# A change to a kernel

A Trainium2 kernel in raw Bass. Each change is traced through the code before it is run; then its result is given, and at the end why.

## The inputs

From the reference program:

~~~python
D_MODEL = 1024
BATCH = 1
SEQ = 512
DEPTH = 1
HGRN_KDIM = 128
HGRN_VDIM = 128
HGRN_HEADS = D_MODEL // HGRN_KDIM
HGRN_WIDTH = HGRN_HEADS * HGRN_KDIM
GLA_CHUNK = 64
SG_CHUNK = 128
SG_GROUP_CH = 128
SG_GROUPS = D_MODEL // SG_GROUP_CH
SG_WIDTH = SG_GROUPS * SG_GROUP_CH
IN_SPLITS = (HGRN_WIDTH, HGRN_WIDTH, HGRN_WIDTH, HGRN_WIDTH, HGRN_WIDTH,
             SG_WIDTH, SG_WIDTH, SG_WIDTH, D_MODEL, D_MODEL)
IN_WIDTH = 5 * HGRN_WIDTH + 3 * SG_WIDTH + 2 * D_MODEL
RMS_EPS = 1e-6
LN_EPS = 1e-5
LB_FLOOR = 1e-20
DEPTH_2 = 2
GRID_W = 64
CTX_LEN = 256
N_MIXERS = 2
BLK = 128
WINDOW = 128
ROPE_BASE = 10000.0
EPS = 1e-6
NEG_INF = -1e30
A_HEADS = 16
A_KV_HEADS = 4
A_GROUP = A_HEADS // A_KV_HEADS
A_HEAD_DIM = 64
A_WIDTH = A_HEADS * A_HEAD_DIM
A_KV_WIDTH = A_KV_HEADS * A_HEAD_DIM
A_IN = A_WIDTH + 2 * A_KV_WIDTH + A_WIDTH
B_HEADS = 16
B_NOPE = 64
B_ROPE = 32
B_V = 64
B_Q_RANK = 256
B_KV_RANK = 128
B_WIDTH = B_HEADS * B_V
_drawn_inputs = setup_inputs
def setup_inputs(seed=0):
    out = dict(first_inputs(seed))
    for name, value in second_inputs(seed + 1).items():
        if name != "x":
            out[name + "_2"] = value
    return out
def setup_inputs(seed=0):
    import zlib
    import numpy as np
    out = dict(_drawn_inputs(seed))
    spreads = {}
    factors = {'gnorm_w': 3.68,
     'ln_w': 5.623,
     'ln_b': 8.0,
     'b_s': 3.073,
     'norm_g_0_2': 8.0,
     'ada_b_0_2': 3.962,
     'a_sinks_0_2': 8.0,
     'norm_g_1_2': 8.0,
     'ada_b_1_2': 5.299,
     'b_q_norm_1_2': 8.0,
     'b_kv_norm_1_2': 8.0}
    for name, (base, spread) in spreads.items():
        noise = np.random.default_rng([zlib.crc32(name.encode()), seed]).standard_normal(out[name].shape)
        drawn = base * np.exp(spread * noise) if base else spread * noise
        out[name] = __import__('jax').numpy.asarray(drawn.astype(out[name].dtype))
    for name, factor in factors.items():
        out[name] = (out[name] * factor).astype(out[name].dtype)
    return out
~~~

## The kernel

This version passes the check below. Parts that the changes do not touch are left out, as marked.

~~~python
import concourse.bass as bass
from concourse import mybir
from contextlib import ExitStack
F32 = mybir.dt.float32
F32R = mybir.dt.float32r
U8 = mybir.dt.uint8
ACT = mybir.ActivationFunctionType
ALU = mybir.AluOpType
AX = mybir.AxisListType
P = 128
D = 1024
KT = D // P
S = 512
NT = S // P
C = 256
HEADS = 8
PAIRS = HEADS // 2
GCH = 8
STRIP = 256
RMS_EPS = 1e-6
LN_EPS = 1e-5
# ... lines 22 to 30 stand in the diff
B_QK = B_NOPE + B_ROPE
ALL = C + S
NC = C // P
BLK = 128
NEG_INF = -1e30
EPS = 1e-6
class Phase:
    def __init__(self, before, iters, strips, counted=True):
        self.iters, self.strips = iters, strips
        self.split = [i for i, s in enumerate(strips) if s != "ada"]
        self.n0 = before.n0 + before.iters * len(before.strips) if before else 0
# ... lines 42 to 46 left out
        self.last = before.strips[-2:] if before else ()
# ... lines 48 to 55 left out
    def j(self, s):
        return sum(i < s and i not in self.split for i in range(len(self.strips)))
    def a(self, it, s):
        m = len(self.strips) - len(self.split)
        return m * it + (self.a0 + sum(i < s and i not in self.split for i in range(len(self.strips))))
def block_kernel(nc, t):
    ctx = ExitStack()
    with ctx:
        place = {"at": (nc.sbuf_base + 63) // 64 * 64}
        def at(name, shape, dtype, offset):
            return nc.alloc_sbuf_tensor_at(name, shape, dtype, offset=offset)
        def region(nbytes):
            start = place["at"]
            place["at"] += (nbytes + 31) // 32 * 32
            assert place["at"] <= nc.sbuf_usable_end, place["at"] - nc.sbuf_usable_end
            return start
        KB = 1024
        r_raw, r_w = region(16 * KB), region(32 * KB)
        r_h, r_ya, r_yb = region(32 * KB), region(32 * KB), region(32 * KB)
# ... lines 75 to 102 left out
        r_s = region(20 * KB)
# ... lines 104 to 115 left out
        ident = at("ident", [P, P], F32, region(512))
# ... lines 117 to 129 left out
        sin_a = at("sin_a", [P, S], F32, r_s + 18 * KB)
        mask_a = at("mask_a", [P, C + 3 * BLK], F32, r_s + 16 * KB)
        q_sk = [at(f"q_sk{n}", [P, A_GROUP, ALL], F32R, r_h + 12 * KB * n) for n in range(2)]
        kh_sk = [at(f"kh_sk{n}", [P, ALL], F32R, r_yb + 6 * KB * n) for n in range(2)]
        kl_sk = [at(f"kl_sk{n}", [P, ALL], F32R, r_yb + 6 * KB * n + 3 * KB) for n in range(2)]
        PROB = C + 3 * BLK
        prob = [at(f"prob{n}", [P, PROB], F32, b + 4 * PROB * i) for n, (b, i) in enumerate(
            [(r_h + 24 * KB, 0), (r_h + 24 * KB, 1), (r_h + 24 * KB, 2), (r_w + 8 * KB, 0), (r_w + 8 * KB, 1),
             (r_w + 8 * KB, 2), (r_w + 24 * KB, 0), (r_w + 24 * KB, 1)])]
        pT = [at(f"pT{n}", [P, S], F32, r_tmp + 2 * KB * n) for n in range(4)]
# ... lines 140 to 146 stand in the diff
        o_gated = [at(f"o_gated{n}", [P, 2, P], F32, r_ya + 30 * KB + KB * n) for n in range(2)]
        sink_neg = at("sink_neg", [P, A_HEADS], F32, r_w + 31 * KB + 512)
        a_hi6 = at("a_hi6", [P, 6, ALL], F32R, r_yb + 12 * KB)
# ... lines 150 to 187 left out
        lb_raw = at("lb_raw", [P, 2, HEADS], F32, region(64))
        lb_exp = at("lb_exp", [P, 2, HEADS], F32, region(64))
        lb_sum = at("lb_sum", [P, 2, HEADS], F32, region(64))
        lb_soft = at("lb_soft", [P, 2, HEADS], F32, region(64))
        lb = at("lb", [P, 2, HEADS], F32, region(64))
        lb_floor = at("lb_floor", [P, 2, HEADS], F32, region(64))
        lb_rest = at("lb_rest", [P, 2, HEADS], F32, region(64))
# ... lines 195 to 201 stand in the diff
        sink8 = at("sink8", [P, A_HEADS], F32, region(64))
        mods = at("mods", [P, 2, KT], F32, region(64))
        a_small = at("a_small", [P, 2, 8], F32, region(64))
        ps = ctx.enter_context(nc.psum_tensor("ps", [P, 8, S], F32))
        def sem(name):
            return ctx.enter_context(nc.semaphore(name))
        s_raw = [sem("s_raw0"), sem("s_raw1")]
        s_hi = sem("s_hi")
# ... lines 210 to 216 stand in the diff
        s_const = sem("s_const")
        s_ones = sem("s_ones")
        s_vt = sem("s_vt")
        s_setup = sem("s_setup")
# ... lines 221 to 280 left out
        s_aqh = sem("s_aqh")
        s_aql = sem("s_aql")
# ... lines 283 to 289 stand in the diff
        s_apl = sem("s_apl")
# ... lines 291 to 296 stand in the diff
        s_arow = sem("s_arow")
        s_agh = sem("s_agh")
# ... lines 299 to 320 left out
        IN = {n: i * D for i, n in enumerate(
# ... lines 322 to 327 left out
        heads = Phase(None, PAIRS, HEAD_STRIPS)
        gates = Phase(heads, GCH // 2, GATE_STRIPS)
        merge = Phase(gates, KT // 2, MERGE_STRIPS)
# ... lines 331 to 368 left out
        def _(sp):
            sp.dma_start(x_tok[:, :, :], t["x"][0, :, :].rearrange("(n p) d -> p n d", p=P)).then_inc(s_x, 16)
            sp.dma_start(ident[:, :], t["ident"]).then_inc(s_const, 16)
# ... lines 372 to 377 left out
            def load(ph, it, s, src):
                n = ph.n(it, s)
                if s >= 2 or ph.last or not (isinstance(it, int) and it == 0):
# ... lines 381 to 383 left out
                    if kinds[0] == "ada":
                        sp.wait_ge(s_ada, ph.a(it, s) - (2 - splits) + 1)
                    else:
                        sp.wait_ge(s_lo, ph.k(it, s) - splits + 1)
                for dst, part in src:
                    sp.dma_start(dst, part).then_inc(s_raw[s % 2], 16 * (2 // len(src)))
            def heads_it(it):
                for s, kind in enumerate(HEAD_STRIPS):
# ... lines 392 to 394 left out
                    src = (ada0 if kind == "ada" else w_in)[:, :, bass.ds(c, STRIP)]
# ... lines 396 to 414 left out
            def merge_it(it):
                c, ca = it * STRIP, 2 * it * STRIP
                for s, kind in enumerate(MERGE_STRIPS):
                    if kind == "ada":
                        src = ada1[:, :, bass.ds(ca + (4 + merge.j(s)) * STRIP, STRIP)]
                    elif kind in ("ma", "mb"):
                        src = w_in[:, :, bass.ds(c + IN[kind], STRIP)]
                    else:
                        src = (wpa if kind == "pa" else wpb)[:, :, bass.ds(c, STRIP)]
# ... lines 424 to 439 left out
            sp.dma_start(sink8[:, :], t["a_sinks_0_2"].partition_broadcast(P)).then_inc(s_taba, 16)
# ... lines 441 to 450 left out
            sp.dma_start(mask_a[:, :], t["mask_a"]).then_inc(s_mska, 16)
# ... lines 452 to 455 left out
            for g in range(1, A_KV):
                for half in range(2):
                    low, up_ = slice(half * A_HD, (half + 1) * A_HD), slice((1 - half) * A_HD, (2 - half) * A_HD)
                    sp.wait_ge(s_aql, 2 * (g - 1) + half + 1)
                    dst = q_sk[g % 2][:, :, :].rearrange("p (m h) s -> p m h s", h=2)[up_, :, half, :]
                    sp.dma_start(dst.bitcast(F32), q_all[low, 2 * g:2 * g + 2, :]).then_inc(s_aqd, 16)
# ... lines 462 to 482 left out
        def _(act):
            def hi(ph, it, s, used=None):
# ... lines 485 to 490 left out
                nc.scalar.activation(w_hi[:, ph.w(s), :], raw[:, s % 2, :], ACT.Copy).then_inc(s_hi, 1)
            act.wait_ge(s_lbx, 1)
            nc.scalar.activation(lb_exp[:, :, :], lb_raw[:, :, :], ACT.Exp).then_inc(s_lbx, 1)
            for k in range(KT):
                act.wait_ge(s_xt, k + 1)
                nc.scalar.activation(xT[:, k, :], ps[:, k % 2, :], ACT.Copy).then_inc(s_xe, 1)
# ... lines 497 to 500 left out
            hi(heads, 0, 0)
            act.wait_ge(s_ms, 1)
            nc.scalar.activation(tmp[:, 3, :], tmp[:, 2, :], ACT.Sqrt).then_inc(s_rs, 1)
            for k in range(KT):
                act.wait_ge(s_h, k + 1)
                nc.scalar.activation(h_hi[:, k, :], tmp[:, k % 2, :], ACT.Copy).then_inc(s_hh, 1)
# ... lines 507 to 519 stand in the diff
                        hi(heads, it, heads.split[x + 1])
                    else:
                        hi(heads, it + 1, 0)
                    for j in range(2):
# ... lines 524 to 526 left out
                        act.wait_ge(s_proj, heads.t(it, s) + j + 1)
                        bank, a, b = ps[:, j, :], tmp[:, 2 * j, :], tmp[:, 2 * j + 1, :]
                        if kind != "i" and not (first and s == 0):
                            act.wait_ge(s_free, heads.t(it, s) + j - 1)
                        if kind == "v":
                            nc.scalar.activation(a, bank, ACT.Square).then_inc(s_sig, 1)
                            act.wait_ge(s_pre, 2 * it + j + 1)
                            nc.scalar.activation(a, b, ACT.Sigmoid).then_inc(s_sig, 1)
                        elif kind in ("ff", "fb"):
                            nc.scalar.activation(a, bank, ACT.Sigmoid)
# ... lines 537 to 542 stand in the diff
                    act.wait_ge(s_y, g + 1)
                    nc.scalar.activation(kf[:, :, :], kf_new[:, :, :], ACT.Copy)
                    nc.scalar.activation(kb[:, :, :], kb_new[:, :, :], ACT.Copy).then_inc(s_kcopy, 1)
                    act.wait_ge(s_gla, 12 * g + 1)
                    nc.scalar.activation(a_diag[:, :, :, :].rearrange("p h n s -> p (h n s)"),
                                         ps[:, 2:4, :].rearrange("p a s -> p (a s)"), ACT.Copy).then_inc(s_gcp_act, 1)
                if tt == 7:
                    act.wait_ge(s_gla, 12 * g + 9)
                    nc.scalar.activation(a_128[:, :, :, :].rearrange("p h n s -> p (h n s)"),
                                         ps[:, 2:4, :].rearrange("p a s -> p (a s)"), ACT.Copy).then_inc(s_gcp_act, 1)
                if tt == 8:
                    act.wait_ge(s_gla, 12 * g + 10)
                    nc.scalar.activation(a_256[:, :, :, :].rearrange("p h n s -> p (h n s)"),
                                         ps[:, 2:6, :].rearrange("p a s -> p (a s)"), ACT.Copy).then_inc(s_gcp_act, 1)
# ... lines 557 to 560 left out
                    act.wait_ge(s_gms, g + 1)
                    nc.scalar.activation(qb[:, :, :], kf[:, :, :], ACT.Sqrt).then_inc(s_grs, 1)
# ... lines 563 to 571 stand in the diff
            g_last = PAIRS - 1
            for g in range(GCH):
                it, s = g // 2, 2 * (g % 2)
                for j in range(2):
# ... lines 576 to 586 left out
                    if tt >= 12:
                        act.wait_ge(s_y, PAIRS + 1)
                        for k in (2 * (tt - 12), 2 * (tt - 12) + 1):
                            nc.scalar.activation(ya_hi[:, k, :], y_a[:, k, :], ACT.Copy).then_inc(s_yah, 1)
                    act.wait_ge(s_proj, gates.t(it, s) + j + 1)
                    if j == 0:
                        act.wait_ge(s_free, gates.t(it, s) - 1)
                        nc.scalar.activation(tmp[:, 0, :], ps[:, 0, :], ACT.Square).then_inc(s_sigg, 1)
                        act.wait_ge(s_preg, g + 1)
                        nc.scalar.activation(tmp[:, 0, :], tmp[:, 1, :], ACT.Sigmoid).then_inc(s_sigg, 1)
# ... lines 597 to 608 stand in the diff
                        hi(merge, it, merge.split[x + 1])
                    else:
                        hi(merge, it + 1, 0)
                    if kind in ("ma", "mb"):
                        for j in range(2):
# ... lines 614 to 619 stand in the diff
            act.wait_ge(s_proj, outs.t0)
            for k in range(KT):
                act.wait_ge(s_m, k // 2 + 1)
                nc.scalar.activation(h_hi[:, k, :], merged[:, k, :], ACT.Copy).then_inc(s_mh, 1)
            act.wait_ge(s_yal, KT)
            for k in range(KT):
                act.wait_ge(s_xt, KT + k + 1)
                nc.scalar.activation(xT[:, k, :], ps[:, 2 + k % 4, :], ACT.Copy).then_inc(s_xe, 1)
# ... lines 628 to 630 left out
            for k in range(KT):
                act.wait_ge(s_ct, k + 1)
                nc.scalar.activation(xcT[:, k, :], ps[:, 6 + k % 2, 0:C], ACT.Copy).then_inc(s_ctx, 1)
# ... lines 634 to 653 left out
            def parts(hi_of):
                for k, (dst, src) in enumerate(hi_of):
                    cnt["h"] += 1
                    act.wait_ge(s_nh, cnt["h"])
                    nc.scalar.activation(dst, src, ACT.Copy).then_inc(s_nhh, 1)
# ... lines 659 to 695 left out
            def exps(u, x, prob, src, scale, small):
                act.wait_ge(s_neg, u + 1)
                n = src.shape[-1]
                nc.scalar.activation(prob[:, x % 2, 0:n], src, ACT.Exp, bias=small[:, x % 2, 1:2], scale=scale,
                                     accum_out=small[:, x % 2, 2:3]).then_inc(s_exp, 1)
            def turned(u, x, n, pT):
# ... lines 702 to 705 left out
                nc.scalar.activation(pT[:, x % 2, 0:w], ps[:, 4, 0:w], ACT.Copy).then_inc(s_cpa, 1)
            def a_stage(g, piece):
                if piece == 0:
                    if g >= 2:
                        act.wait_ge(s_asc, 4 * (NC + NT) * (g - 1))
                    nc.scalar.activation(kh_sk[g % 2][:, :], k_all[:, g, :], ACT.Copy).then_inc(s_akh, 1)
                else:
                    half = piece - 1
                    heads_of = q_sk[g % 2][:, :, :].rearrange("p (m h) s -> p m h s", h=2)
                    r = slice(half * A_HD, (half + 1) * A_HD)
# ... lines 716 to 724 stand in the diff
                if c >= 4:
                    act.wait_ge(s_apv, c - 3)
                nc.scalar.activation(pT[c % 4][:, :], ps[:, 4, :], ACT.Copy).then_inc(s_aph, 1)
            def a_split(g):
                act.wait_ge(s_akl, A_KV)
                act.wait_ge(s_aout, (NC + NT) * (g + 1))
                for k in (2 * g, 2 * g + 1):
                    nc.scalar.activation(a_hi(k), q_all[:, k, :], ACT.Copy).then_inc(s_agh, 1)
# ... lines 733 to 735 left out
            for x in range(A_QUADS + 1):
# ... lines 737 to 742 left out
                if x < A_QUADS:
                    u = 4 * x
                    act.wait_ge(s_asum, x + 1)
                    nc.scalar.activation(e_sink[:, u:u + 4], e_sink[:, u:u + 4], ACT.Exp).then_inc(s_asink, 1)
# ... lines 747 to 752 left out
            act.wait_ge(s_atr, FIRST[A_QUADS])
# ... lines 754 to 798 left out
            for k in range(KT):
                cnt["h"] += 1
                act.wait_ge(s_nh, cnt["h"])
                nc.scalar.activation(ya_hi[:, k, :], pair(k)[:, 0:S], ACT.Copy).then_inc(s_nhh, 1)
# ... lines 803 to 806 left out
            for n in range(NT):
                for h in range(2):
                    x = 2 * n + h
                    act.wait_ge(s_ft, x + 1)
                    nc.scalar.activation(out_tok[:, n, h * S:(h + 1) * S], ps[:, 4 + x % 2, :], ACT.Copy).then_inc(s_fe, 1)
        @block.gpsimd
        def _(pool):
            def lo(ph, it, s):
# ... lines 815 to 820 stand in the diff
                pool.wait_ge(s_hh, k + 1)
                nc.gpsimd.tensor_tensor(h_lo[:, k, :], tmp[:, k % 2, :], h_hi[:, k, :].bitcast(F32),
                                        ALU.subtract).then_inc(s_hl, 1)
            for s in heads.split[1:]:
                lo(heads, 0, s)
            with pool.Fori(1, PAIRS) as it:
                for s in heads.split:
                    lo(heads, it, s)
            lo(gates, 0, 0)
            pool.wait_ge(s_lnp, 48)
            for n in range(NT):
# ... lines 832 to 834 left out
                nc.gpsimd.tensor_tensor(vs[:, n, :], vs[:, n, :], ln_b_all[:, :], ALU.add).then_inc(s_vs, 1)
# ... lines 836 to 862 left out
            def low(parts):
# ... lines 864 to 888 left out
                                        ALU.subtract).then_inc(s_akl, 1)
            def q_low(g, half):
# ... lines 891 to 897 stand in the diff
                last.then_inc(s_aql, 1)
            def a_spread(x):
# ... lines 900 to 905 stand in the diff
                nc.gpsimd.tensor_copy(r_bc[x % 2][:, :, :], r_inv[:, 4 * x:4 * x + 4].unsqueeze(2).to_broadcast([P, A_GROUP, A_HD])).then_inc(s_abc, 1)
            def a_split(g):
# ... lines 908 to 916 stand in the diff
                        k_low(g + 1)
                    elif i <= 2:
                        q_low(g + 1, i - 1)
                elif 1 <= i <= 3:
# ... lines 921 to 945 left out
        def _(dve):
            v = nc.vector
            chain = {"n": 0}
            def link(ins):
                chain["n"] = chain["n"] + 1
                ins.then_inc(s_dve, 1)
                dve.wait_ge(s_dve, chain["n"])
# ... lines 953 to 961 left out
            link(v.tensor_tensor(lb[:, :, :], lb_soft[:, :, :], lb_soft[:, :, :], ALU.subtract))
            link(v.tensor_scalar(lb_floor[:, :, :], lb[:, :, :], LB_FLOOR, None, ALU.max))
            link(v.tensor_scalar(lb_rest[:, :, :], lb[:, :, :], -1.0, 1.0, ALU.mult, ALU.add))
            dve.wait_ge(s_sqm, KT)
            link(v.tensor_scalar(tmp[:, 3, :], ps[:, 2, :], 1.0 / D, RMS_EPS, ALU.mult, ALU.add))
            v.reciprocal(tmp[:, 2, :], tmp[:, 3, :]).then_inc(s_ms, 1)
            dve.wait_ge(s_rs, 1)
            for k in range(KT):
                if k >= 2:
                    dve.wait_ge(s_hl, k - 1)
# ... lines 972 to 979 stand in the diff
                v.tensor_tensor(qf[:, :, :], q_new[:, :, :], f_f[:, :, :], ALU.mult)
                v.tensor_tensor(qb[:, :, :], q_new[:, :, :], f_b[:, :, :], ALU.mult).then_inc(s_gprep, 1)
            def gla_double(g, l):
# ... lines 983 to 987 left out
                else:
                    src = tot_a if l % 2 == 0 else tot_b
# ... lines 990 to 1008 left out
            def gla_keep(g, l):
                bank = 2 + 2 * (l % 2)
                v.copy_predicated(a_diag[:, :, :, :].rearrange("p h n s -> p (h n) s"),
                                  masks[:, l - 1, :].unsqueeze(1).to_broadcast([P, 2 * NT, P]),
                                  ps[:, bank:bank + 2, :].rearrange("p a (n s) -> p (a n) s", s=P)).then_inc(s_gcp_dve, 1)
            def gla_norm(g):
                dve.wait_ge(s_gla, 12 * g + 12)
                v.tensor_scalar(kb[:, :, :], ps[:, 4:6, :], 1.0 / P, RMS_EPS, ALU.mult, ALU.add).then_inc(s_gcp_dve, 1)
# ... lines 1017 to 1022 left out
                v.tensor_tensor(y_a[:, bass.ds(2 * g, 2), :], kb[:, :, :], g_a[:, :, :], ALU.mult).then_inc(s_y, 1)
                dve.wait_ge(s_y, g + 2)
            def head_tiles(it, first):
                g = it - 1
                sig = 12 * it
                for x, s in enumerate(heads.split):
                    kind = HEAD_STRIPS[s]
                    for j in range(2):
# ... lines 1031 to 1043 left out
                        bank, a, b = ps[:, j, :], tmp[:, 2 * j, :], tmp[:, 2 * j + 1, :]
# ... lines 1045 to 1049 left out
                        elif kind == "ga":
                            sig += 1
                            dve.wait_ge(s_sig, sig)
                            v.tensor_tensor(g_a[:, j, :], bank, a, ALU.mult).then_inc(s_free, 1)
                        elif kind == "v":
                            sig += 1
                            dve.wait_ge(s_sig, sig)
                            v.tensor_scalar(b, a, GELU_B, GELU_A, ALU.mult, ALU.add).then_inc(s_dve, 1)
                            link_at(it, 2 * j + 1)
                            v.tensor_tensor(b, b, bank, ALU.mult).then_inc(s_pre, 1)
                            sig += 1
                            dve.wait_ge(s_sig, sig)
                            v.tensor_tensor(vs[:, 2 * j:2 * j + 2, bass.ds(it * STRIP, STRIP)],
                                            bank.rearrange("p (n c) -> p n c", c=STRIP),
                                            a.rearrange("p (n c) -> p n c", c=STRIP), ALU.mult).then_inc(s_free, 1)
                        elif kind == "i":
                            dve.wait_ge(s_proj, heads.t(it, s) + j + 1)
                            v.tensor_copy(v_tok[:, 2 * j:2 * j + 2, :],
                                          bank.rearrange("p (n c) -> p n c", c=STRIP)).then_inc(s_free, 1)
# ... lines 1069 to 1075 left out
                    if kind == "fb":
                        dve.wait_ge(s_free, heads.t(it, s) + 2)
                        v.tensor_tensor(k_sum[:, :, :], kf_new[:, :, :], kb_new[:, :, :], ALU.add).then_inc(s_ks, 1)
# ... lines 1079 to 1138 left out
            def merge_dve(it):
                for x, s in enumerate(merge.split):
                    for j in range(2):
                        col = bass.ds(2 * it + j, 1)
                        if x in (0, 2):
                            dve.wait_ge(s_sigm, 4 * it + x + j + 1)
                            dve.wait_ge(s_free, merge.t(it, s) + j)
                            dve.sem_inc(s_free, 1)
                        elif x == 1:
                            dve.wait_ge(s_proj, merge.t(it, s) + j + 1)
                            v.tensor_tensor(merged[:, col, :], ps[:, j, :], tmp[:, j, :], ALU.mult).then_inc(s_free, 1)
                        else:
                            dve.wait_ge(s_proj, merge.t(it, s) + j + 1)
                            v.tensor_tensor(tmp[:, 2 + j, :], ps[:, j, :], tmp[:, 2 + j, :], ALU.mult).then_inc(s_dve, 1)
                            dve.wait_ge(s_dve, 2 * it + base_m + j + 1)
                            v.tensor_tensor(merged[:, col, :], merged[:, col, :], tmp[:, 2 + j, :], ALU.add).then_inc(s_free, 1)
                dve.wait_ge(s_free, merge.t(it, 4) + 2)
# ... lines 1156 to 1159 left out
            def residual(tiles):
                for k in tiles:
                    dve.wait_ge(s_xe, KT + k + 1)
                    dve.wait_ge(s_proj, outs.t0 + k + 1)
                    v.tensor_tensor(xT[:, k, :], xT[:, k, :], ps[:, k % 2, :], ALU.add).then_inc(s_free, 1)
# ... lines 1165 to 1189 left out
            dve.wait_ge(s_adaev, 24)
            ada_a = modulation(0, "norm_g_0_2")
            done = {"h": 0}
            def modulate(x, n, a, o, root, rootw):
                for k in range(KT):
# ... lines 1195 to 1197 left out
                    v.tensor_scalar(tmp[:, k % 2, 0:n], tmp[:, k % 2, 0:n], mods[:, o, k:k + 1], a[:, 0, k, o:o + 1],
                                    ALU.mult, ALU.add).then_inc(s_nh, 1)
# ... lines 1200 to 1234 left out
            for j in range(2):
                dve.wait_ge(s_proj, a_kv.t(0, 1) + j + 1)
                dst = va[:, NC:NC + NT, :] if j == 0 else va[:, 0:NC, :]
                src = ps[:, 2 * j:2 * j + (2, 1)[j], :].rearrange("p a s -> p (a s)").rearrange("p (n c) -> p n c", c=STRIP)
                v.tensor_copy(dst, src).then_inc(s_free, 1)
# ... lines 1240 to 1247 left out
            def a_max(x, h):
                g, i = QUADS[x]
                n = P * len(BLOCKS[x])
                u = 4 * x + h
                dve.wait_ge(s_asc, u + 1)
# ... lines 1253 to 1277 stand in the diff
                    dve.wait_ge(s_apv, c - 3)
# ... lines 1279 to 1287 stand in the diff
                dve.wait_ge(s_apv, FIRST[x + 1])
                gate = g_ctx[:, 2 * g:2 * g + 2, i * P:(i + 1) * P] if i < NC else g_lat[:, 2 * g:2 * g + 2, (i - NC) * P:(i - NC + 1) * P]
                dve.wait_ge(s_arow, x + 1)
                bank = ps[:, 6 + x % 2, :].rearrange("p (a m q) -> p a m q", a=2, m=2)
                link(v.tensor_tensor(o_gated[x % 2][:, :, :], bank[:, 0], gate, ALU.mult))
                v.tensor_tensor(q_all[:, 2 * g:2 * g + 2, i * P:(i + 1) * P], bank[:, 1], o_gated[x % 2][:, :, :],
# ... lines 1294 to 1309 left out
            def weighed(u, x, dst):
                dve.wait_ge(s_pv, u + 1)
                v.tensor_scalar(dst, ps[:, 6, 0:A_HD], a_small[:, x % 2, 6:7], None, ALU.mult).then_inc(s_oo, 1)
# ... lines 1313 to 1316 left out
            for half in range(2):
                low, up_ = slice(half * A_HD, (half + 1) * A_HD), slice((1 - half) * A_HD, (2 - half) * A_HD)
                dve.wait_ge(s_aqh, half + 1)
# ... lines 1320 to 1343 left out
            for k in range(KT):
# ... lines 1345 to 1347 left out
                v.scalar_tensor_tensor(xcT[:, k, :], ps[:, 2 * j + 1, 0:C], ada_a[:, 2, k, 1:2], xcT[:, k, :],
                                       ALU.mult, ALU.add).then_inc(s_free, 1)
# ... lines 1350 to 1409 left out
            for x in range(len(units) + 2):
                u = x
                if x < len(units):
                    dve.wait_ge(s_sc, u + 1)
                    src = ps[:, 2 * (x % 2):2 * (x % 2) + 2, :].rearrange("p a s -> p (a s)")[:, 0:ALL]
# ... lines 1415 to 1431 left out
            for k in range(KT):
                dve.wait_ge(s_proj, b_out.t0 + k + 1)
                v.scalar_tensor_tensor(x1T[:, k, :], ps[:, k % 2, :], ada_b[:, 2, k, 0:1], x1T[:, k, :],
                                       ALU.mult, ALU.add).then_inc(s_free, 1)
# ... lines 1436 to 1440 left out
        def _(pe):
# ... lines 1442 to 1445 left out
            nc.tensor.transpose(ps[:, 3, 0:VROWS], vec_rows[0:VROWS, :], ident[0:VROWS, 0:VROWS]).then_inc(s_vt, 1)
# ... lines 1447 to 1461 left out
            def project(ph, it, s, j, tok, xh=h_hi, xl=h_lo, ready=None):
# ... lines 1463 to 1475 left out
                else:
                    c = slice(j * P, (j + 1) * P)
                    for k in range(KT):
                        if ready:
                            pe.wait_ge(ready[0], ready[1] + k + 1)
                        mm(ps[:, j, :], wh[:, k, c], xh[:, k, :], start=(k == 0), stop=False)
# ... lines 1482 to 1501 stand in the diff
                    pe.wait_ge(s_y, g + 1)
# ... lines 1503 to 1506 left out
                elif step <= 7:
# ... lines 1508 to 1540 left out
                elif step == 10:
                    pe.wait_ge(s_gcp_act, 3 * g + 3)
                    for h in range(2):
                        for n in range(NT):
# ... lines 1545 to 1548 left out
                            for i, (m, a) in enumerate(att):
# ... lines 1550 to 1554 left out
                last.then_inc(s_gla, 1)
            def head_tiles(it, first):
# ... lines 1557 to 1564 stand in the diff
                        project(heads, it, s, j, kind in ("v", "i"), ready=(s_hl, 0) if first and tt == 0 else None)
                        if not first:
                            if tt == 0:
# ... lines 1568 to 1573 stand in the diff
            def mix(g):
                if g == 0:
                    pe.wait_ge(s_vs, NT)
                    pe.wait_ge(s_wst, 2)
                    pe.wait_ge(s_adaev, gates.a0)
# ... lines 1579 to 1583 left out
            for g in range(GCH):
                it, s = g // 2, 2 * (g % 2)
                for j in range(2):
# ... lines 1587 to 1589 left out
                    if tt <= 10:
                        gla(PAIRS - 1, tt + 1)
# ... lines 1592 to 1599 stand in the diff
                for s, kind in enumerate(MERGE_STRIPS):
                    if kind == "ada":
# ... lines 1602 to 1607 stand in the diff
            for k in range(KT):
                if k >= 4:
                    pe.wait_ge(s_xe, KT + k - 3)
                for n in range(NT):
                    last = nc.tensor.transpose(ps[:, 2 + k % 4, n * P:(n + 1) * P], x_again[:, n, k * P:(k + 1) * P], ident[:, :])
# ... lines 1613 to 1615 left out
            def norm(src_tiles, n, banks=(2,)):
                for k in range(src_tiles):
                    cnt["sq"] += 1
                    pe.wait_ge(s_nsq, cnt["sq"])
                    for b, w in zip(banks, n):
                        src = (tmp[:, k % 2, :] if len(banks) == 1 else
# ... lines 1622 to 1630 left out
            pe.wait_ge(s_adaev, 24)
# ... lines 1632 to 1888 left out
def tables():
# ... lines 1890 to 1896 left out
    def rotary(dim, heads, ahead=0):
# ... lines 1898 to 1907 left out
    mask_a = np.zeros((P, C + 3 * BLK), np.float32)
# ... lines 1909 to 1928 left out
~~~

## The check

Each version is built for the chip and then run in the instruction-level simulator with its race detector on. The run must end, and the outputs must be finite and agree with the reference within bounds. A version can fail by a data race, a semaphore race, a deadlock, NaN or inf, wrong values, a read of memory that it has not written, or a refusal by the build. The simulator fills memory that was never written with NaN and refuses most reads of bytes that still belong to an earlier tile. The race detector takes semaphore waits and drains, with what follows from them, as order. Queue order serves between TensorE's matmuls and transposes, except in the row-tile case below; on another engine it does not order a compute instruction's write after an earlier compute instruction's read, whatever the distance. It also counts as data races, when nothing orders them, two engines on one PSUM bank and 32-partition quadrant, reads included; two matmuls from different row tiles of one tiling mode into one bank and quadrant; and two Pool instructions in which different Q7 cores both read or both write the same 16 partitions, the cores being counted from each operand's start partition. A wait on an engine's compute instruction covers its earlier compute instructions. Most reads of SBUF or PSUM bytes last written under another tensor's name are refused, padding included.

## Change 1, to the kernel above

~~~diff
--- before.py
+++ after.py
@@ -22,9 +22,9 @@
 LB_FLOOR = 1e-20
 GELU_A = 2.0 * 0.7978845608028654
 GELU_B = GELU_A * 0.044715
-HEAD_STRIPS = ("q", "v", "ff", "ada", "fb", "i", "ga", "ada")
+HEAD_STRIPS = ("q", "v", "ff", "ada", "fb", "i", "ada", "ga")
 GATE_STRIPS = ("u|gb", "ada", "u|gb", "ada")
-MERGE_STRIPS = ("ma", "pa", "ada", "mb", "pb", "ada")
+MERGE_STRIPS = ("ma", "pa", "ada", "mb", "ada", "pb")
 OUT_STRIPS = ("o", "o")
 A_HEADS, A_KV, A_HD, A_GROUP = 16, 4, 64, 4
 B_HEADS, B_NOPE, B_ROPE, B_V, B_QR, B_KVR = 16, 64, 32, 64, 256, 128
@@ -140,7 +140,6 @@
         A_QUADS = A_KV * (NC + NT)
         m_neg = at("m_neg", [P, 4 * A_QUADS], F32, r_s + 16 * KB + 4 * PROB)
         p_sum = at("p_sum", [P, 4 * A_QUADS], F32, r_s + 16 * KB + 4 * PROB + 384)
-        m_raw = at("m_raw", [P, 4 * A_QUADS], F32, r_s + 16 * KB + 4 * PROB + 768)
         r_inv = at("r_inv", [P, 4 * A_QUADS], F32, r_s + 16 * KB + 4 * PROB + 1152)
         e_sink = at("e_sink", [P, 4 * A_QUADS], F32, r_w + 31 * KB)
         r_bc = [at(f"r_bc{n}", [P, A_GROUP, A_HD], F32, r_w + 29 * KB + KB * n) for n in range(2)]
@@ -195,7 +194,11 @@
         ada = at("ada", [P, 96], F32, region(384))
         c_sig = at("c_sig", [P, 2, KT], F32, region(64))
         c_raw = cols("c_2").tensor[:, ROW["c_2"][0]:ROW["c_2"][0] + 16].rearrange("p (o k) -> p o k", o=2)
-        cT = at("cT", [P, KT, 2], F32, region(64))
+        cT = at("cT", [P, 2 * KT + 32], F32, region(192))
+        ada_sb = [at(f"ada_sb{n}", [P, STRIP], F32, b) for n, b in enumerate((r_s + 10 * KB, r_yb + 4 * KB, r_s + 16 * KB))]
+        def ada_mid(ph, it, s):
+            return ada_sb[0 if ph is heads else 1 if ph is gates and it == 0 else 2]
+        pick2 = at("pick2", [P, 2], F32, region(32))
         v_stat = at("v_stat", [P, NT, 2], F32, r_mv)
         v_rstd = at("v_rstd", [P, NT], F32, r_mv + 32)
         v_bn = at("v_bn", [P, 2, 6], F32, r_mv + 64)
@@ -210,7 +213,10 @@
         s_lo = sem("s_lo")
         s_proj = sem("s_proj")
         s_ada = sem("s_ada")
+        s_adasb = sem("s_adasb")
+        s_adasum = sem("s_adasum")
         s_adaev = sem("s_adaev")
+        s_czero = sem("s_czero")
         s_free = sem("s_free")
         s_sig = sem("s_sig")
         s_pre = sem("s_pre")
@@ -283,7 +289,6 @@
         s_aqd = sem("s_aqd")
         s_asc = sem("s_asc")
         s_amax = sem("s_amax")
-        s_aneg = sem("s_aneg")
         s_aexp = sem("s_aexp")
         s_atr = sem("s_atr")
         s_aph = sem("s_aph")
@@ -291,6 +296,7 @@
         s_apv = sem("s_apv")
         s_aout = sem("s_aout")
         s_asink = sem("s_asink")
+        s_asums = sem("s_asums")
         s_ainv = sem("s_ainv")
         s_asum = sem("s_asum")
         s_abc = sem("s_abc")
@@ -507,13 +513,18 @@
             act.wait_ge(s_wst, 1)
             nc.scalar.activation(wsT[:, :, :].rearrange("p g s -> p (g s)"), ps[:, 4:6, :].rearrange("p a s -> p (a s)"), ACT.Copy).then_inc(s_wst, 1)
             nc.scalar.activation(c_sig[:, :, :], c_raw, ACT.Sigmoid).then_inc(s_setup, 1)
+            def ada_part(ph, it, s, bank):
+                act.wait_ge(s_ada, ph.a(it, s) + 1)
+                nc.scalar.activation(ada_mid(ph, it, s)[:, :], ps[:, bank, 0:STRIP], ACT.Copy).then_inc(s_adasb, 1)
+            def ada_out(ph, it, s, bank):
+                act.wait_ge(s_adasum, ph.a(it, s) + 1)
+                nc.scalar.activation(ada[:, bass.ds(4 * ph.a(it, s), 4)], ps[:, bank, STRIP:STRIP + 4],
+                                     ACT.Copy).then_inc(s_adaev, 1)
             def head_tiles(it, first):
                 sig = 13 * it
                 for s, kind in enumerate(HEAD_STRIPS):
                     if kind == "ada":
-                        act.wait_ge(s_ada, heads.a(it, s) + 1)
-                        nc.scalar.activation(ada[:, bass.ds(4 * heads.a(it, s), 4)],
-                                             ps[:, 6 + heads.j(s), 0:4], ACT.Copy).then_inc(s_adaev, 1)
+                        ada_part(heads, it, s, 6 + heads.j(s))
                         continue
                     x = heads.split.index(s)
                     if x + 1 < NSPLIT_H:
@@ -537,6 +548,8 @@
                             nc.scalar.activation(b, bank, ACT.Sigmoid, scale=-1.0).then_inc(s_sig, 1)
                         elif kind in ("q", "ga"):
                             nc.scalar.activation(a, bank, ACT.Sigmoid).then_inc(s_sig, 1)
+                        if j == 0 and s in (4, 7):
+                            ada_out(heads, it, s - 1, 6 + heads.j(s - 1))
             def gla_act(g, tt):
                 if tt == 0:
                     act.wait_ge(s_ks, g + 1)
@@ -563,9 +576,6 @@
             head_tiles(0, True)
             with act.Fori(1, PAIRS) as it:
                 head_tiles(it, False)
-            def ada_out(ph, it, s, bank):
-                act.wait_ge(s_ada, ph.a(it, s) + 1)
-                nc.scalar.activation(ada[:, bass.ds(4 * ph.a(it, s), 4)], ps[:, bank, 0:4], ACT.Copy).then_inc(s_adaev, 1)
             def split_y(g):
                 act.wait_ge(s_yb, g + 1)
                 nc.scalar.activation(yb_hi[:, g, :], tmp[:, 3, :], ACT.Copy).then_inc(s_ybh, 1)
@@ -597,12 +607,15 @@
                     else:
                         act.wait_ge(s_free, gates.t(it, s))
                         nc.scalar.activation(tmp[:, 2, :], ps[:, 1, :], ACT.Sigmoid).then_inc(s_sigg, 1)
-                ada_out(gates, it, s + 1, 6)
+                    if j == 0 and g:
+                        ada_out(gates, (g - 1) // 2, 2 * ((g - 1) % 2) + 1, 6)
+                ada_part(gates, it, s + 1, 6)
             split_y(GCH - 1)
+            ada_out(gates, gates.iters - 1, 3, 6)
             def merge_act(it):
                 for s, kind in enumerate(MERGE_STRIPS):
                     if kind == "ada":
-                        ada_out(merge, it, s, 7 - merge.j(s))
+                        ada_part(merge, it, s, 7 - merge.j(s))
                         continue
                     x = merge.split.index(s)
                     if x < 3:
@@ -614,6 +627,10 @@
                             act.wait_ge(s_proj, merge.t(it, s) + j + 1)
                             act.wait_ge(s_free, merge.t(it, s) + j - 1)
                             nc.scalar.activation(tmp[:, x + j, :], ps[:, j, :], ACT.Sigmoid).then_inc(s_sigm, 1)
+                            if j == 1 and s == 3:
+                                ada_out(merge, it, 2, 7)
+                    elif s == 5:
+                        ada_out(merge, it, 4, 6)
             act.wait_ge(s_ybl, GCH)
             with act.Fori(0, merge.iters) as it:
                 merge_act(it)
@@ -716,9 +733,9 @@
                     nc.scalar.activation(heads_of[r, :, half, :], q_all[r, 2 * g:2 * g + 2, :], ACT.Copy).then_inc(s_aqh, 1)
             def a_exp(x, h):
                 u, n = 4 * x + h, P * len(BLOCKS[x])
-                act.wait_ge(s_aneg, 2 * x + h // 2 + 1)
+                act.wait_ge(s_amax, u + 1)
                 p = prob[u % 8][:, 0:n]
-                nc.scalar.activation(p, p, ACT.Exp, bias=m_neg[:, u:u + 1], scale=float(A_HD) ** -0.5,
+                nc.scalar.activation(p, p, ACT.Exp, bias=m_neg[:, u:u + 1], scale=-1.0,
                                      accum_out=p_sum[:, u:u + 1]).then_inc(s_aexp, 1)
             def a_even(c):
                 act.wait_ge(s_atr, c + 1)
@@ -815,6 +832,7 @@
                 pool.wait_ge(s_hi, ph.k(it, s) + 1)
                 nc.gpsimd.tensor_tensor(w_lo[:, ph.w(s), :], raw[:, s % 2, :], w_hi[:, ph.w(s), :].bitcast(F32),
                                         ALU.subtract).then_inc(s_lo, 1)
+            nc.gpsimd.memset(cT[:, :], 0.0).then_inc(s_czero, 1)
             nc.gpsimd.memset(ones[:, :], 1.0).then_inc(s_ones, 1)
             lo(heads, 0, 0)
             for k in range(KT):
@@ -891,7 +909,7 @@
                 heads_of = q_sk[g % 2][:, :, :].rearrange("p (m h) s -> p m h s", h=2)
                 r = slice(half * A_HD, (half + 1) * A_HD)
                 pool.wait_ge(s_aqh, 2 * g + half + 1)
-                pool.wait_ge(s_abc, (NC + NT) * (g - 1) + half + 2)
+                pool.wait_ge(s_asum, (NC + NT) * (g - 1) + half + 3)
                 for m in range(2):
                     q = q_all[r, 2 * g + m, :]
                     last = nc.gpsimd.tensor_tensor(q, q, heads_of[r, m, half, :].bitcast(F32), ALU.subtract)
@@ -900,6 +918,10 @@
                 g, i = divmod(x, NC + NT)
                 if i == 3 and g + 1 < A_KV:
                     pool.wait_ge(s_aql, 2 * (g + 1))
+                u = 4 * x
+                pool.wait_ge(s_aexp, u + 4)
+                pool.wait_ge(s_asink, x + 1)
+                nc.gpsimd.tensor_tensor(r_inv[:, u:u + 4], p_sum[:, u:u + 4], e_sink[:, u:u + 4], ALU.add).then_inc(s_asums, 1)
                 pool.wait_ge(s_ainv, x + 1)
                 if x >= 2:
                     pool.wait_ge(s_arow, x - 1)
@@ -908,9 +930,17 @@
                 for k in (2 * g, 2 * g + 1):
                     pool.wait_ge(s_agh, k + 1)
                     nc.gpsimd.tensor_tensor(a_lo[:, k, :], q_all[:, k, :], a_hi(k).bitcast(F32), ALU.subtract).then_inc(s_agl, 1)
+            def a_sinks(x):
+                u, g = 4 * x, x // (NC + NT)
+                pool.wait_ge(s_amax, u + 4)
+                nc.gpsimd.tensor_tensor(e_sink[:, u:u + 4], m_neg[:, u:u + 4], sink8[:, A_GROUP * g:A_GROUP * (g + 1)],
+                                        ALU.add).then_inc(s_asum, 1)
             k_low(0)
+            a_sinks(0)
             for x in range(A_QUADS):
                 a_spread(x)
+                if x + 1 < A_QUADS:
+                    a_sinks(x + 1)
                 g, i = divmod(x, NC + NT)
                 if g + 1 < A_KV:
                     if i == 0:
@@ -972,8 +1002,11 @@
                 v.scalar_tensor_tensor(tmp[:, k % 2, :], xT[:, k, :], cols("norm_w")[:, k:k + 1], tmp[:, 3, :],
                                        ALU.mult, ALU.mult).then_inc(s_h, 1)
             dve.wait_ge(s_setup, 1)
-            v.tensor_tensor(cT[:, :, :].rearrange("p k o -> p o k"), c_raw, c_sig[:, :, :],
+            dve.wait_ge(s_czero, 1)
+            v.tensor_tensor(cT[:, 0:2 * KT].rearrange("p (k o) -> p o k", o=2), c_raw, c_sig[:, :, :],
                             ALU.mult).then_inc(s_setup, 1)
+            pairs = ident[:, :].rearrange("p (q r) -> p r q", r=32)[:, 0:2, :]
+            v.tensor_reduce(pick2[:, :], pairs, AX.X, ALU.add).then_inc(s_setup, 1)
             def flat(x):
                 return x[:, :, :].rearrange("p h s -> p (h s)")
             def gla_init(g):
@@ -1253,25 +1286,16 @@
                 if x >= 2 and h == 0:
                     dve.wait_ge(s_atr, FIRST[x - 1])
                 src = ps[:, 2 * (u % 2):2 * (u % 2) + 2, :].rearrange("p a s -> p (a s)")[:, 0:n]
-                out, peak = prob[u % 8][:, 0:n], m_raw[:, u:u + 1]
+                out, low, sink = prob[u % 8][:, 0:n], m_neg[:, u:u + 1], sink_neg[:, A_GROUP * g + h:A_GROUP * g + h + 1]
                 if i == NC:
                     mk = bass.AP(tensor=mask_a[:, :].tensor, offset=mask_a[:, :].offset,
                                  ap=[mask_a[:, :].ap[0], [C + BLK, 2], [1, C]])
                     v.tensor_tensor_reduce(out=out.rearrange("p (a b) -> p a b", a=2), in0=src.rearrange("p (a b) -> p a b", a=2),
-                                           in1=mk, scale=1.0, scalar=NEG_INF, op0=ALU.add, op1=ALU.max,
-                                           accum_out=peak).then_inc(s_amax, 1)
+                                           in1=mk, scale=-float(A_HD) ** -0.5, scalar=sink, op0=ALU.add, op1=ALU.min,
+                                           accum_out=low).then_inc(s_amax, 1)
                 else:
-                    v.tensor_tensor_reduce(out=out, in0=src, in1=mask_a[:, 0:n], scale=1.0, scalar=NEG_INF,
-                                           op0=ALU.add, op1=ALU.max, accum_out=peak).then_inc(s_amax, 1)
-                if h % 2:
-                    dve.wait_ge(s_amax, u + 1)
-                    v.scalar_tensor_tensor(m_neg[:, u - 1:u + 1], m_raw[:, u - 1:u + 1], -float(A_HD) ** -0.5,
-                                           sink_neg[:, A_GROUP * g + h - 1:A_GROUP * g + h + 1], ALU.mult,
-                                           ALU.min).then_inc(s_aneg, 1)
-                if h == 3:
-                    dve.wait_ge(s_aneg, 2 * x + 2)
-                    v.tensor_tensor(e_sink[:, u - 3:u + 1], m_neg[:, u - 3:u + 1], sink8[:, A_GROUP * g:A_GROUP * (g + 1)],
-                                    ALU.add).then_inc(s_asum, 1)
+                    v.tensor_tensor_reduce(out=out, in0=src, in1=mask_a[:, 0:n], scale=-float(A_HD) ** -0.5, scalar=sink,
+                                           op0=ALU.add, op1=ALU.min, accum_out=low).then_inc(s_amax, 1)
             def a_odd(c):
                 dve.wait_ge(s_atr, c + 1)
                 if c >= 4:
@@ -1279,9 +1303,7 @@
                 v.tensor_copy(pT[c % 4][:, :], ps[:, 5, :]).then_inc(s_apl, 1)
             def a_inverse(x):
                 u = 4 * x
-                dve.wait_ge(s_aexp, u + 4)
-                dve.wait_ge(s_asink, x + 1)
-                link(v.tensor_tensor(r_inv[:, u:u + 4], p_sum[:, u:u + 4], e_sink[:, u:u + 4], ALU.add))
+                dve.wait_ge(s_asums, x + 1)
                 v.reciprocal(r_inv[:, u:u + 4], r_inv[:, u:u + 4]).then_inc(s_ainv, 1)
             def a_done(x):
                 g, i = QUADS[x]
@@ -1482,20 +1504,22 @@
                         mm(ps[:, j, :], wh[:, k, c], xl[:, k, :], start=False, stop=False)
                         last = mm(ps[:, j, :], wl[:, k, c], xh[:, k, :], start=False, stop=(k == KT - 1))
                 last.then_inc(s_proj, 1)
-            def ada_strip(ph, it, s, bank=None):
+            def ada_strip(ph, it, s, bank):
                 a = ph.a(it, s)
                 pe.wait_ge(s_raw[s % 2], 16 * ph.n(it, s) + 32 - 16 * (s % 2))
-                if bank == 6:
+                if not (isinstance(a, int) and a < 1):
                     pe.wait_ge(s_adaev, a)
-                elif not (isinstance(a, int) and a < 2):
-                    pe.wait_ge(s_adaev, a - 1)
-                bank = 6 + ph.j(s) if bank is None else bank
                 w = k_of(raw, s % 2)
+                for k in range(KT):
+                    q = k % 4 * 32
+                    last = mm(ps[q:q + 32, bank, 0:STRIP], cT[:, 2 * k:2 * k + 32], w[:, k, :], start=(k < 4), stop=(k >= 4))
+                last.then_inc(s_ada, 1)
+            def ada_sum(ph, it, s, bank):
+                pe.wait_ge(s_adasb, ph.a(it, s) + 1)
                 for m in range(2):
-                    for k in range(KT):
-                        last = mm(ps[:, bank, 2 * m:2 * m + 2], w[:, k, m * P:(m + 1) * P], cT[:, k, :],
-                                  start=(k == 0), stop=(k == KT - 1))
-                last.then_inc(s_ada, 1)
+                    last = mm(ps[:, bank, STRIP + 2 * m:STRIP + 2 * m + 2], ada_mid(ph, it, s)[:, m * P:(m + 1) * P], pick2[:, :],
+                              start=True, stop=True)
+                last.then_inc(s_adasum, 1)
             def gla(g, step):
                 if step == 0:
                     pe.wait_ge(s_ks, g + 1)
@@ -1557,8 +1581,8 @@
                 for s, kind in enumerate(HEAD_STRIPS):
                     if kind == "ada":
                         if first and s == 3:
-                            pe.wait_ge(s_setup, 2)
-                        ada_strip(heads, it, s)
+                            pe.wait_ge(s_setup, 3)
+                        ada_strip(heads, it, s, 6 + heads.j(s))
                         continue
                     for j in range(2):
                         tt = 2 * heads.split.index(s) + j
@@ -1568,6 +1592,8 @@
                                 gla(it - 1, 0)
                             if tt <= 10:
                                 gla(it - 1, tt + 1)
+                        if j == 0 and s in (4, 7):
+                            ada_sum(heads, it, s - 1, 6 + heads.j(s - 1))
             head_tiles(0, True)
             with pe.Fori(1, PAIRS) as it:
                 head_tiles(it, False)
@@ -1592,8 +1618,10 @@
                     project(gates, it, s, j, False)
                     if j == 0 and g:
                         mix(g - 1)
+                        ada_sum(gates, (g - 1) // 2, 2 * ((g - 1) % 2) + 1, 6)
                 ada_strip(gates, it, s + 1, 6)
             mix(GCH - 1)
+            ada_sum(gates, gates.iters - 1, 3, 6)
             pe.wait_ge(s_yal, KT)
             pe.wait_ge(s_ybl, GCH)
             with pe.Fori(0, merge.iters) as it:
@@ -1602,6 +1630,8 @@
                         ada_strip(merge, it, s, 7 - merge.j(s))
                         continue
                     for j in range(2):
+                        if j == 1 and s in (3, 5):
+                            ada_sum(merge, it, s - 1, 7 - merge.j(s - 1))
                         x_hi, x_lo = {"pa": (ya_hi, ya_lo), "pb": (yb_hi, yb_lo)}.get(kind, (h_hi, h_lo))
                         project(merge, it, s, j, False, x_hi, x_lo)
             pe.wait_ge(s_x2, 16)
~~~

### Trace

1. The diff, hunk by hunk.
- Strip tuples: the second "ada" moves ahead of "ga" (heads s=6) and ahead of "pb" (merge s=4).
- `m_raw` and `s_aneg` are removed.
- `cT` becomes [P, 48]. New: `ada_sb[0..2]` ([P, 256] F32 at r_s+10K, r_yb+4K, r_s+16K) and `pick2`.
- New semaphores: `s_adasb`, `s_adasum`, `s_czero`, `s_asums`.
- ACT: `ada_part` copies bank columns 0:256 to `ada_sb`; `ada_out` copies columns 256:260 to `ada`. Banks 6 and 7.
- `a_exp` waits on `s_amax`, with scale -1.
- Pool: memset of `cT`; `q_low` waits on `s_asum`; the `r_inv` add and `a_sinks` move to Pool.
- DVE: writes `cT[:, 0:16]` and `pick2`; `a_max` writes `m_neg` directly with `scalar=sink`.
- PE: `ada_strip` uses four column tiles; `ada_sum` is new; the `s_setup` wait becomes 3.

2. `cT` and `pick2`. The memset covers all 48 columns, and the DVE write waits `s_czero`. The widest read, k=7, is `cT[:, 14:46]`, inside 48. `pick2[p, r]` sums `ident[p, 32q+r]`, so it is 1 where p%32 = r. `s_setup` has three printed increments (ACT, DVE, DVE), and PE's first strip waits for 3, so both tensors are written before any read.

3. `ada_strip` arithmetic. k=0..3 write quadrants 0..3 with start, and k=4..7 add onto the same quadrants. The Trainium skill's "PSUM — Partial Sum Buffer" page says a first matmul clears bits only on the quadrants it writes, so the four groups stay independent. Operands start at partition 0, making these column tiles of one row group. Row 32q+o holds the partial sum over k=q and q+4. `ada_sum` contracts rows with p%32 = o into column 256+2m+o, the old 2m+o layout. Each of its matmuls is start and stop, and a start keeps data, so m=0 survives m=1. All 128×256 values that `ada_part` reads are written.

4. Bank order, heads. a = 2·it + j(s); s=3 gives bank 6, s=6 gives bank 7. The chain: strip → `s_ada` → `ada_part` → `s_adasb` → `ada_sum` → `s_adasum` → `ada_out` → `s_adaev` → strip a+1, which waits `s_adaev >= a+1`. PE issues strip(3), project(4,0), sum, then strip(6), project(7,0), sum. ACT issues `ada_out` after tile (4,0) or (7,0), both ahead of the next strip's needs. For it=3: a=6, 7, and `gates.a0` = 8. The same chain orders `ada_part` a+1's write to `ada_sb` after sum a's read.

5. Gates. Strip g has a = 8+g on bank 6. PE at g+1, j=0 runs `mix(g)`, then `ada_sum` for g. If `mix` uses bank 6, could it overwrite the strip before `ada_part` reads it? The body of `mix` (lines 1579–1583) is left out. The printed wait `s_adaev >= gates.a0` = 8 at g==0 is met by heads' last `ada_out`. ACT's `ada_out` for g-1 sits after tile j=0 and needs only `mix(g-1)` and `ada_part(g-1)`, which come earlier. The last sum and `ada_out` (a=15) follow the loop on both engines.

6. Merge. it=0: s=2 is a=16 on bank 7; s=4 is a=17 on bank 6. PE: project(3,0), sum(16), project(3,1), strip(17), project(5,0), sum(17). ACT: `ada_out(2)` after the (3,1) sigmoid, `ada_part(4)`, the `hi` for s=5, then `ada_out(4)`. Strip 17 waits `s_adaev >= 17`, raised after (3,1). Project(5,0)'s weights come from `hi` at s=3. The last trip ends at a=23, so `s_adaev` reaches 24, matching both waits of 24.

7. The raw buffer and SP. Splits in heads are now 0,1,2,4,5,7. `raw[:, s % 2]` parity: "ada" s=6 uses buffer 0 and "ga" buffer 1. Can a load wait on a strip that PE reaches only after something needing that load? The load for s=0 of the next trip reuses strip 6's buffer and waits on `s_ada`. ACT issues `hi(heads, it + 1, 0)` at s=7 after `ada_part(6)`, so strip 6 is already done. At s=5, ACT's `hi` for split 7 needs load 7, queued behind load 6, which needs `lo` of s=4; that is earlier. With s=0, kinds ("ada","ga") give splits=1, and the wait is a(it,0) - 1 + 1 = 2·it, which is strip a=2·it-1 complete. `kinds`, `splits` and `ph.w` are left out.

8. Aliasing of `ada_sb`. r_s+10K..11K, r_yb+4K..5K and r_s+16K..17K overlay other tensors declared in left-out lines 75–115 and 150–187. `mask_a` at r_s+16K is loaded later, and the waits before its DMA are left out. `ada_sb[1]` lies in r_yb and is last read by sum for g=1, issued at g=2, j=0. If `yb_hi` starts at r_yb with 2 KiB per g, bytes 4K–5K are g=2, written by `split_y(2)` after `s_yb >= 3`. That depends on `mix(2)`, which PE issues after that sum. The offsets are not printed.

9. `a_max`. out = -(s+mask)/8 and low = min(sink_neg, min out). This equals the old min(-max/8, sink_neg), provided `scalar` seeds the reduction as `NEG_INF` did. Exp with scale -1 gives exp((s+mask)/8 + low). A mask of -1e30 becomes 1.25e29, then exp gives 0. `scalar=sink` is a [P,1] fp32 SBUF operand starting at partition 0, like `mask_a`. Whether `tensor_tensor_reduce` accepts a pointer seed, the Trainium skill does not say. `a_exp` reads `m_neg[:, u]` after `s_amax >= u+1`, raised by its writer.

10. Pool neighbours. `a_sinks(x)` writes `e_sink`, and ACT waits `s_asum >= x+1`. The add waits `s_asink` and `s_aexp >= u+4`. DVE's reciprocal waits `s_asums`, and the `r_bc` copy waits `s_ainv`. All these span 128 partitions from 0, so cores match. `q_low` starts at partition 64 for half 1, so its cores differ. Is it ordered against them? For g=0, i=1, Pool issues `a_spread(1)`, `a_sinks(2)`, `q_low(1,0)`. The wait is `s_asum >= 3`, which is `a_sinks(2)` itself, covering earlier Pool work. At i=2, half 1 waits for 4, which is `a_sinks(3)`. For g=2, x=13, the wait is 6·2+3 = 15, which is `a_sinks(14)`. Afterwards, the new add in `a_spread(3)` follows the `s_aql >= 2(g+1)` wait, which covers half 1.

11. Cycles in attention. `a_sinks(x+1)` waits for `a_max(x+1, 3)` behind `a_spread(x)`, which waits for `a_inverse(x)`. That in turn waits for Pool's add x, which needs the exps and sinks of x. A cycle would follow if DVE placed `a_max(x, 3)` or ACT placed exps behind something needing later Pool work. The DVE loop order is left out. The removed `link` guarded only the add → reciprocal pair, now covered by `s_asums`.

12. Weighing. No printed line shows a fault. Open points, by order met: the pointer seed at build (possible H), `ada_sb` overlays (possible G or B), and unseen bank use in `mix` or `gla` (possible B). The riskiest new access is `ada_sum` writing the bank that `ada_part` reads, closed by `pe.wait_ge(s_adasb, ph.a(it, s) + 1)`. The forecast is a pass, with moderate confidence.

Verdict before the run: it passes the check (chance of passing: 62 in 100).

### Result

The version passed the check. It also gave the right result on a Trainium2 chip.

## Why change 1 passed

A near version failed with a data race:

~~~text
RaceCondition: Serialization hazard (Pool instruction with Q7 core 4 reading SBUF partitions 64-79 then Pool instruction with Q7 core 0 reading SBUF partitions 64-79): the earlier instruction is Pool instruction #140 and engine Pool is only synchronized with Pool instructions through #139 when the current instruction issues; two Q7 cores both reading, or both writing, the same 16 SBUF partitions at the same time can corrupt data and hang the Pool engine (seen on trn2 hardware). Make the Pool engine wait for the earlier instruction's completion before it issues the current one.
Earlier instruction:
[cut]
~~~

From that version to this one:

~~~diff
--- before.py
+++ after.py
@@ -141,5 +141,4 @@
         m_neg = at("m_neg", [P, 4 * A_QUADS], F32, r_s + 16 * KB + 4 * PROB)
         p_sum = at("p_sum", [P, 4 * A_QUADS], F32, r_s + 16 * KB + 4 * PROB + 384)
-        m_raw = at("m_raw", [P, 4 * A_QUADS], F32, r_s + 16 * KB + 4 * PROB + 768)
         r_inv = at("r_inv", [P, 4 * A_QUADS], F32, r_s + 16 * KB + 4 * PROB + 1152)
         e_sink = at("e_sink", [P, 4 * A_QUADS], F32, r_w + 31 * KB)
@@ -911,5 +910,5 @@
                 r = slice(half * A_HD, (half + 1) * A_HD)
                 pool.wait_ge(s_aqh, 2 * g + half + 1)
-                pool.wait_ge(s_abc, (NC + NT) * (g - 1) + half + 2)
+                pool.wait_ge(s_asum, (NC + NT) * (g - 1) + half + 3)
                 for m in range(2):
                     q = q_all[r, 2 * g + m, :]
~~~

The weakest place is Pool's `q_low`. With `half` = 1 its operands start at partition 64, so core 0 reads partitions 64-79, which core 4 reads in an instruction spanning 128 partitions. The check's rule, repeated in the message, counts that pair as a race unless Pool waits for the earlier one.

The change adds `a_sinks(x + 1)` between `a_spread(x)` and `q_low`. The near version kept `pool.wait_ge(s_abc, (NC + NT) * (g - 1) + half + 2)`. For `q_low(1, 1)` at x=2 that value is 3, which covers the `r_bc` copy of `a_spread(2)` but not `a_sinks(3)`, issued one instruction later. That fits "synchronized ... through #139" against #140; the names are cut, but the `q_low` wait is the only differing line that orders anything. Before the change the copy was the last printed Pool instruction ahead of `q_low`, so that wait sufficed.

The passing line waits `s_asum >= 6·(g-1) + half + 3` = 4. `s_asum` reaches 4 on `a_sinks(3)` itself, and the wait covers earlier Pool work.

The Trainium skill's "GPSIMD Engine Reference" page says consecutive Pool instructions do not hold the cores together. On trn2 this has been seen to corrupt data and hang the engine, as the message says; no chip run of the near version is shown.

The trace in hindsight. Step 10 decided it: it tied the `s_asum` wait to `a_sinks` (3, 4 and 15 recount correctly) and covered the add that follows through `s_aql`. One phrase in step 6 is wrong: the `hi` that ACT issues between `ada_part(4)` and `ada_out(4)` is `hi(merge, it + 1, 0)`, while strip 5's own `hi` is issued at s=3, as the same step says later. Step 5 (`mix` body), step 7 (`kinds`, `splits`), step 8 (overlay offsets, a guessed `yb_hi` layout) and step 11 (DVE loop order) rested on left-out lines. The run settles those doubts and step 9's: the build accepted `scalar=sink`, no overlay read was refused, no bank conflict or deadlock was reported, and the chip run gave right values. Step 12 named `ada_sum` as riskiest; the near version failed at the Pool wait instead.

To carry over. When a change inserts a Pool instruction ahead of one whose operands start at another partition (64 in `q_low`), and different Q7 cores then both read or both write the same 16 partitions, check that the count the later one waits for covers the newly last instruction, not only the one before it, or that an explicit drain stands between them. Recount that value on the first, middle and last trips.
